# A change to a kernel

A Trainium2 kernel in raw Bass. Each change is traced through the code before it is run; then its result is given, and at the end why.

## The inputs

From the reference program:

~~~python
D_MODEL = 1024
BATCH = 1
SEQ = 512
DEPTH = 2
HEAD_DIM = 64
N_HEADS = D_MODEL // HEAD_DIM
BRANCH_WIDTH = N_HEADS * HEAD_DIM
N_MIXERS = 2
DILATED_PAIRS = ((128, 1), (512, 4), (2048, 16))
N_DIL_GROUPS = len(DILATED_PAIRS)
T5_BUCKETS = 32
T5_MAX_DISTANCE = 1024
GRID_W = 64
NA_ROWS = 8
NA_COLS = 16
NA_COL_BLOCK = 16
NA_SLAB = NA_COL_BLOCK + NA_COLS
RMS_EPS = 1e-6
NEG_INF = -1e30
N_A_LAYERS = (DEPTH + N_MIXERS - 1) // N_MIXERS
N_B_LAYERS = DEPTH // N_MIXERS
A_IN_COLS = N_DIL_GROUPS * 3 * BRANCH_WIDTH + BRANCH_WIDTH
B_IN_COLS = 4 * BRANCH_WIDTH
DEPTH_2 = 1
RWKV_HEADS = 8
RWKV_HEAD_DIM = 64
RWKV_WIDTH = RWKV_HEADS * RWKV_HEAD_DIM
DECAY_LORA = 64
ICLR_LORA = 64
GN_EPS = 64e-5
ATT_HEADS = 8
ATT_HEAD_DIM = 64
ATT_WIDTH = ATT_HEADS * ATT_HEAD_DIM
KV_LATENT = 128
IDX_HEADS = 8
IDX_HEAD_DIM = 64
TOPK_MAX = 256
Q_BLOCK = 128
NUM_BUCKETS = 32
MAX_DISTANCE = 128
NORM_EPS = 1e-6
N_SHIFT = 3 * RWKV_WIDTH + DECAY_LORA + ICLR_LORA
def setup_inputs(seed=0):
    out = dict(first_inputs(seed))
    for name, value in second_inputs(seed + 1).items():
        if name != "x":
            out[name + "_2"] = value
    return out
def setup_inputs(seed=0):
    import zlib
    import numpy as np
    out = dict(_drawn_inputs(seed))
    spreads = {}
    factors = {'norm_gain': 8.0,
     'a_q_gain': 8.0,
     'a_k_gain': 8.0,
     't5_bias': 8.0,
     'b_q_gain': 8.0,
     'b_k_gain': 8.0,
     'b_rpb': 7.016,
     'ada_b_2': 5.012,
     'norm_g_2': 4.584,
     'w2_2': 7.31,
     'a0_2': 2.811,
     'k_k_2': 49.984,
     'k_a_2': 4.95,
     'lnx_g_2': 64.0,
     'lnx_b_2': 200.0,
     'kv_norm_g_2': 24.944,
     'w_uk_2': 3.067,
     'rel_bias_2': 42.914,
     'w0_2': 3.783}
    for name, (base, spread) in spreads.items():
        noise = np.random.default_rng([zlib.crc32(name.encode()), seed]).standard_normal(out[name].shape)
        drawn = base * np.exp(spread * noise) if base else spread * noise
        out[name] = __import__('jax').numpy.asarray(drawn.astype(out[name].dtype))
    for name, factor in factors.items():
        out[name] = (out[name] * factor).astype(out[name].dtype)
    return out
~~~

## The kernel

This version passes the check below. Parts that the changes do not touch are left out, as marked.

~~~python
from contextlib import ExitStack
import numpy as np
import concourse.bass as bass
from concourse import mybir
F32 = mybir.dt.float32
F32R = mybir.dt.float32r
ALU = mybir.AluOpType
ACT = mybir.ActivationFunctionType
P = 128
SEQ = 512
D = 1024
KT = D // P
HEADS = 16
HD = 64
PAIRS = HEADS // 2
EPS = 1e-6
MODS = 3 * KT
ADA_SLOTS = 3
BH = 3
NEG = -1e30
HUGE = 3e38
LN_EXP_SET = "natural_log_exp_and_others"
T5_BUCKETS = 32
REL = 256
# ... lines 25 to 32 left out
CH = 64
NCH = SEQ // CH
LEVELS = 6
CONST_COLS = {}
def shape_constants():
# ... lines 38 to 43 left out
    segs = []
    for blk, k0, n in ((0, 0, 256), (1, 0, 384), (3, 256, 256)):
# ... lines 46 to 54 left out
    same = s // CH == t // CH
# ... lines 56 to 63 left out
    for group in (general, parts):
        at = 0
# ... lines 66 to 69 left out
    def buckets_a(rel):
        half, exact = T5_BUCKETS // 2, T5_BUCKETS // 4
# ... lines 72 to 85 left out
        for row in range(A_ROWS):
# ... lines 87 to 106 left out
    T.held = []
    nc.all_engine_barrier()
def col(tile, k):
    return tile[:, k:k + 1]
def stage_in(nc, T, I):
    with ExitStack() as ctx:
        sb = lambda n, s: ctx.enter_context(nc.sbuf_tensor(n, s, F32))
        sem = lambda n: T.sem(n)
# ... lines 115 to 134 left out
        at = {8 * REL: REL}
        with nc.Block() as block:
# ... lines 137 to 186 left out
            def _(act):
# ... lines 188 to 192 left out
                for i in range(2):
                    half = slice(i * D // 2, (i + 1) * D // 2)
# ... lines 195 to 210 left out
                nc.scalar.activation(T.rn[:, :], ps_ss[:, :], ACT.Ln, scale=1.0 / D, bias=T.eps[:, 0:1]).then_inc(s_ln, 1)
                act.wait_ge(s_ln, 1)
                nc.scalar.activation(T.rn[:, :], T.rn[:, :], ACT.Exp, scale=-0.5).then_inc(s_ln, 1)
# ... lines 214 to 224 left out
def add_square(nc, dve, T, sq, squared, added, k):
# ... lines 226 to 228 left out
    nc.vector.tensor_tensor(T.rn[:, :], T.rn[:, :], sq[:, k % 2, :], ALU.add).then_inc(added, 1)
def split_product(nc, out, lh, ll, rh, rl, first, last):
    nc.tensor.matmul(out, lh, rl, start=first, stop=False)
    nc.tensor.matmul(out, ll, rh, start=False, stop=False)
    return nc.tensor.matmul(out, lh, rh, start=False, stop=last)
def attention_layer(nc, T, I, L):
    G = L.groups
    NQK = 2 * G
    GATE = NQK
    UNITS = NQK + 1 + (2 if L.turn_v else 4)
    NR = NQK + (2 if L.turn_v else 1)
    VB = 0 if L.turn_v else G
    RING = L.ring
# ... lines 242 to 248 stand in the diff
    w_out = I[L.w_out][0].rearrange("(k p) n -> p k n", p=P)
    X, Y, HH, HL = L.x, L.y, T.HH, T.HL
    N_RING = NR * PAIRS + KT
    order = [("ring", n) for n in range(RING)]
    feed = {}
    for p in range(PAIRS):
        for u in range(UNITS):
# ... lines 256 to 265 left out
    place = {b: n for n, b in enumerate(order)}
    def wait_slot_free(eng, b):
        if b[0] == "v":
            if b[1]:
                eng.wait_ge(s_proj, UNITS * b[1])
        elif b[1] >= RING:
            p, u = divmod(b[1] - RING, NR)
            if p < PAIRS:
                eng.wait_ge(s_proj, UNITS * p + u + 1)
            else:
                eng.wait_ge(s_op, b[1] - RING - NR * PAIRS + 1)
    def slot_of(b):
        return RING + b[2] if b[0] == "v" else b[1] % RING
    def block_src(b):
        if b[0] == "v":
            c0 = L.w_cols(NR + b[2], b[1])
            return w_in[:, :, c0:c0 + P]
        p, i = divmod(b[1], NR)
        if p < PAIRS:
            return w_in[:, :, L.w_cols(i, p):L.w_cols(i, p) + P]
        m = b[1] - NR * PAIRS
        return w_out[:, :, m * P:(m + 1) * P]
    with ExitStack() as ctx:
        sb = lambda n, s: ctx.enter_context(nc.sbuf_tensor(f"{name}_{n}", s, F32))
        pb = lambda n, s: ctx.enter_context(nc.psum_tensor(f"{name}_{n}", s, F32))
        rb = lambda n, s: ctx.enter_context(nc.sbuf_tensor(f"{name}_{n}", s, F32R))
        sem = lambda n: T.sem(f"{name}_{n}")
        raw = sb("w_raw", [P, RAW, KT, P])
        wh, wl = rb("w_high", [P, RING + VB, KT, P]), rb("w_low", [P, RING + VB, KT, P])
        qk = sb("qk", [P, 2, NQK, SEQ])
        vt = sb("v", [P, 2, 4, VW])
        gate = sb("gate", [P, 2, SEQ])
        sq = sb("sq", [P, 2, SEQ])
        sqh, sql = rb("sq_high", [P, SEQ]), rb("sq_low", [P, SEQ])
        gtmp = sq[:, 0, :]
        rn = sb("rn", [P, SEQ])
# ... lines 302 to 309 stand in the diff
        total = sb("total", [P, 2])
        inv = sb("inv", [P, 2])
        if L.turn_v:
            vfm = sb("v_feature_major", [P, SEQ])
        if L.masked:
            raw_bias = sb("raw_bias", [P, BH, L.raw_cols])
# ... lines 316 to 318 left out
            ada_w = sb("ada_w", [P, ADA_SLOTS, D])
            ada_sum = sb("ada_sum", [P, 3, D])
            s_as = sem("ada_summed")
            cvec, cact, adab = sb("cvec", [P, KT]), sb("cact", [P, KT]), sb("adab", [P, MODS])
            ps_mod = pb("mod", [P, 512])
# ... lines 324 to 332 stand in the diff
        s_wh, s_wl = sem("w_high"), sem("w_low")
        s_hh, s_yh = sem("h_high"), sem("y_high")
        s_yl = sem("y_low")
        s_bias = [sem(f"bias{i}") for i in range(BH)]
        s_bm = sem("bias_masked")
        s_nsq, s_nss, s_nln, s_nr, s_ht, s_h = sem("nsq"), sem("nss"), sem("nln"), sem("nr"), sem("ht"), sem("h")
        s_g, s_acc = sem("gains_ready"), sem("squares_added")
        s_proj, s_pf = sem("projected"), sem("proj_free")
        s_sq, s_ss, s_ln, s_r = sem("squared"), sem("sum_sq"), sem("ln"), sem("r")
        s_sqh, s_sql = sem("sq_high"), sem("sq_low")
        s_ge, s_gs = sem("gate_exp"), sem("gate_step")
# ... lines 344 to 351 stand in the diff
        @block.sync
        def _(sp):
            def load(n):
# ... lines 355 to 357 left out
            with nc.allow_non_contiguous_dma(reason="per-feature gains, once"):
                for half in range(2):
                    for n, (src, gi) in enumerate(L.gain_src):
                        sp.dma_start(gains[half * HD:(half + 1) * HD, n:n + 1], src(gi)).then_inc(s_small, 16)
            if L.masked:
                sp.dma_start(T.band[:, :], I["k_band"]).then_inc(s_band, 16)
                with nc.allow_non_contiguous_dma(reason="per-feature vectors, once"):
                    for dst, src, k in ((cvec, I["c_2"][0], KT), (adab, I["ada_b_2"][0], MODS)):
# ... lines 366 to 370 left out
        def _(pe):
            def sum_squares(p, u):
                n = NQK * p + u
# ... lines 374 to 378 left out
            def project(p, u):
                n = UNITS * p + u
                if n >= 2:
                    pe.wait_ge(s_pf, n - 1)
                out = ps_proj[:, n % 2, :]
                if u < NR:
                    b = ("ring", NR * p + u)
                    pe.wait_ge(s_wl, place[b] + 1)
                    i = slot_of(b)
                    for k in range(KT):
                        if n == 0:
                            pe.wait_ge(s_h, k + 1)
                        mm = split_product(nc, out, wh[:, i, k, :], wl[:, i, k, :], HH[:, k, :], HL[:, k, :], k == 0,
                                           k == KT - 1)
                        if k == 3 and 1 <= u <= NQK:
                            sum_squares(p, u - 1)
                elif L.turn_v:
                    pe.wait_ge(s_pf, UNITS * p + NQK + 2)
                    for c in range(4):
                        mm = nc.tensor.transpose(out[:, c * P:(c + 1) * P], vfm[:, c * P:(c + 1) * P], T.ident)
                else:
                    c = u - GATE - 1
                    if c == 0:
                        pe.wait_ge(s_wl, place["v", p, G - 1] + 1)
                    cs = slice(c * P, (c + 1) * P)
                    for k in range(KT):
                        mm = split_product(nc, out[:, 0:VW].rearrange("p (g n) -> p g n", g=G),
# ... lines 406 to 457 stand in the diff
                if k == 0:
                    pe.wait_ge(s_wl, place[b] + 1)
                    if m == 0:
                        pe.wait_ge(s_pf, UNITS * PAIRS)
# ... lines 462 to 469 left out
            def early_out(k):
                for m in range(EARLY):
                    out_product(m, k)
            def modulate(n):
                if n == 0:
                    pe.wait_ge(s_as, MODS)
                mm = nc.tensor.matmul(ps_mod[:, n:n + 1], ada_sum[:, n // KT, n % KT * P:(n % KT + 1) * P],
                                      T.ones[:, 0:1], start=True, stop=True)
                if n == MODS - 1:
# ... lines 479 to 502 stand in the diff
                if m >= EARLY:
                    for k in range(KT):
                        out_product(m, k)
            pe.wait_ge(s_ln, NQK * PAIRS)
# ... lines 507 to 509 left out
        def _(act):
            nc.scalar.preload_act_table_set(LN_EXP_SET)
            def load_bias(head):
                act.dma_start((raw_bias if L.masked else bias)[:, head % BH, :], L.bias_ap(head))\
                    .then_inc(s_bias[head % BH], 16)
# ... lines 515 to 520 left out
            for k in range(KT):
                act.wait_ge(s_ht, k + 1)
                nc.scalar.activation(HH[:, k, :], logits[:, k % 2, 0:SEQ], ACT.Copy).then_inc(s_hh, 1)
# ... lines 524 to 527 left out
            for head in range(BH):
                load_bias(head)
            def inv_norm(p, u):
                n = NQK * p + u
                act.wait_ge(s_ss, n + 1)
                if n:
                    act.wait_ge(s_pf, UNITS * p + u if u else UNITS * (p - 1) + NQK)
                nc.scalar.activation(rn[:, :], ps_ss[:, :], ACT.Ln, scale=1.0 / HD, bias=T.eps[:, 0:1]).then_inc(s_ln, 1)
                act.wait_ge(s_ln, n + 1)
                nc.scalar.activation(rn[:, :], rn[:, :], ACT.Exp, scale=-0.5).then_inc(s_r, 1)
            def after_projection(p, u):
                act.wait_ge(s_proj, UNITS * p + u + 1)
                if u < NQK:
                    n = NQK * p + u
                    if n >= 2:
                        act.wait_ge(s_sql, n - 1)
                    if p and u == 0:
                        act.wait_ge(s_pf, UNITS * (p - 1) + GATE + 1)
                    nc.scalar.activation(sq[:, u % 2, :], ps_proj[:, (UNITS * p + u) % 2, :], ACT.Square).then_inc(s_sq, 1)
                    act.wait_ge(s_sq, n + 1)
                    if n:
                        act.wait_ge(s_ss, n)
                    nc.scalar.activation(sqh[:, :], sq[:, u % 2, :], ACT.Copy).then_inc(s_sqh, 1)
                if u == GATE:
                    if p:
                        act.wait_ge(s_pf, UNITS * (p - 1) + GATE + 1)
                    act.wait_ge(s_sql, NQK * p + NQK - 1)
# ... lines 555 to 583 stand in the diff
            if L.masked:
                act.wait_ge(s_cin, 32)
                nc.scalar.activation(cact[:, :], cvec[:, :], ACT.Exp, scale=-1.0).then_inc(s_ce, 1)
            for u in range(UNITS):
                if 1 <= u <= NQK:
                    inv_norm(0, u - 1)
                after_projection(0, u)
# ... lines 591 to 611 stand in the diff
                    split_high(order[first_free + m])
                act.wait_ge(s_xn, m + 1)
                if m == 0:
                    act.wait_ge(s_pf, UNITS * PAIRS)
# ... lines 616 to 619 left out
            nc.scalar.activation(T.rn[:, :], ps_ss[:, :], ACT.Ln, scale=1.0 / D, bias=T.eps[:, 0:1]).then_inc(s_nln, 1)
            act.wait_ge(s_nln, 1)
            nc.scalar.activation(T.rn[:, :], T.rn[:, :], ACT.Exp, scale=-0.5).then_inc(s_nr, 1)
        @block.gpsimd
        def _(pool):
# ... lines 625 to 629 left out
            def mask(head):
                pool.wait_ge(s_bias[head % BH], 16 * (head // BH + 1))
                if head >= BH:
                    q, h = divmod(head - BH, 2)
                    pool.wait_ge(s_l2, SLOTS * q + SLOTS - 1 + h)
                for c0, w, r0, m0 in L.mask_plan:
                    nc.gpsimd.tensor_tensor(bias[:, head % BH, c0:c0 + w], raw_bias[:, head % BH, r0:r0 + w],
                                            T.band[:, m0:m0 + w], ALU.add).then_inc(s_bm, 1)
# ... lines 638 to 665 left out
        def _(dve):
# ... lines 667 to 677 left out
            dve.wait_ge(s_small, 16 * 2 * NQK)
            for n in range(0, NQK, 2):
                nc.vector.tensor_scalar(col(gains, n), col(gains, n), HD ** -0.5, None, ALU.mult).then_inc(s_g, 1)
            dve.wait_ge(s_g, G)
            def take(p, u):
                n = UNITS * p + u
                src = ps_proj[:, n % 2, :]
                d = p % 2
                if u < NQK:
                    dve.wait_ge(s_r, NQK * p + u + 1)
                    if u % 2 == 0:
                        out = qk[:, d, u, :].rearrange("p (r j) -> p r j", j=P)[:, :, ::-1]
                        v = lambda x: x.rearrange("p (r j) -> p r j", j=P)
                        nc.vector.scalar_tensor_tensor(out=out, in0=v(src), scalar=col(gains, u), in1=v(rn[:, :]),
                                                       op0=ALU.mult, op1=ALU.mult).then_inc(s_pf, 1)
                    else:
                        nc.vector.scalar_tensor_tensor(out=qk[:, d, u, :], in0=src, scalar=col(gains, u), in1=rn[:, :],
                                                       op0=ALU.mult, op1=ALU.mult).then_inc(s_pf, 1)
                elif u == GATE:
                    dve.wait_ge(s_ge, p + 1)
                    nc.vector.tensor_scalar(gtmp, gtmp, 1.0, None, ALU.add).then_inc(s_gs, 1)
                    dve.wait_ge(s_gs, 2 * p + 1)
                    nc.vector.reciprocal(gtmp, gtmp).then_inc(s_gs, 1)
                    dve.wait_ge(s_gs, 2 * p + 2)
                    nc.vector.tensor_tensor(gate[:, d, :], src, gtmp, ALU.mult).then_inc(s_pf, 1)
                elif L.turn_v:
                    dve.wait_ge(s_proj, n + 1)
                    out = vfm[:, :] if u == GATE + 1 else vt[:, d, :, :].rearrange("p c n -> p (c n)")
                    nc.vector.tensor_copy(out, src).then_inc(s_pf, 1)
# ... lines 707 to 714 stand in the diff
                else:
                    dve.wait_ge(s_bias[head % BH], 16 * (head // BH + 1))
                dve.wait_ge(s_S, A + 1)
# ... lines 718 to 759 stand in the diff
                nc.vector.tensor_scalar(cact[:, :], cact[:, :], 1.0, None, ALU.add).then_inc(s_c, 1)
                dve.wait_ge(s_c, 1)
                nc.vector.reciprocal(cact[:, :], cact[:, :]).then_inc(s_c, 1)
                dve.wait_ge(s_c, 2)
# ... lines 764 to 789 stand in the diff
                        dve.wait_ge(s_c, 3)
                        nc.vector.tensor_scalar(into, rows, col(cact, 0), None, ALU.mult).then_inc(s_as, 1)
                    else:
                        dve.wait_ge(s_as, n - 2)
                        nc.vector.scalar_tensor_tensor(out=into, in0=rows, scalar=col(cact, n // 3), in1=into,
                                                       op0=ALU.mult, op1=ALU.add).then_inc(s_as, 1)
            if L.masked:
                dve.wait_ge(s_mod, 1)
                nc.vector.tensor_tensor(T.mod[:, :], ps_mod[:, 0:MODS], adab[:, :], ALU.add)
            for m in range(KT):
                dve.wait_ge(s_op, m + 1)
                out, i0, i1 = L.reorder(L.x_out[:, m, :], ps_proj[:, m % 2, :], X[:, m, :])
                nc.vector.tensor_tensor(out, i0, i1, ALU.add).then_inc(s_xn, 1)
# ... lines 803 to 805 left out
def layer_a(T, I):
    L = Space()
    L.name, L.index, L.groups = "a", 0, 3
# ... lines 809 to 815 stand in the diff
    L.gain_src = [((lambda g: I["a_q_gain"][0, g].rearrange("(d o) -> d o", o=1)) if t == 0 else
                   (lambda g: I["a_k_gain"][0, g].rearrange("(d o) -> d o", o=1)), g)
                  for g in range(3) for t in range(2)]
# ... lines 819 to 826 stand in the diff
    def reorder(out, psum, x):
        o = out.rearrange("p (j c r) -> p c r j", j=16, c=4, r=8)
        v = lambda a: a.rearrange("p (c r j) -> p c r j", c=4, r=8, j=16)
        return o, v(psum), v(x)
    L.reorder = reorder
    return L
def layer_b(T, I):
    L = Space()
    L.name, L.index, L.groups = "b", 1, 1
# ... lines 836 to 853 stand in the diff
                                  ap=[[8, 16], [B_Y * 8, 8], [1, 384]])
    def reorder(out, psum, x):
# ... lines 856 to 858 left out
    L.reorder = reorder
    return L
class Ring:
    def __init__(self, nc, T, name, tile, blocks):
# ... lines 863 to 865 left out
        for n, pieces in enumerate(blocks):
# ... lines 867 to 873 left out
    def at(self, n):
# ... lines 875 to 877 left out
C_COLS = dict(pr=0, pk=512, pv=1024, wdad=1536, za=1664, q=2176, ckv=2688, zb=2816, qi=3328, ki=3840, wi=3904,
# ... lines 879 to 883 left out
def modulated_projections(nc, T, I):
    X, HH, HL = T.X0, T.HH, T.HL
    with ExitStack() as ctx:
        sb = lambda n, s: ctx.enter_context(nc.sbuf_tensor(f"m_{n}", s, F32))
        pb = lambda n, s: ctx.enter_context(nc.psum_tensor(f"m_{n}", s, F32))
        sem = lambda n: T.sem(f"m_{n}")
# ... lines 890 to 913 left out
        for kind in ("ckv", "ki", "qi"):
            n = 4 if kind == "qi" else 1
            for j in range(n):
                plan.append((kind, TILE0[kind] + j))
                c0 = C_COLS[kind] + j * P
# ... lines 919 to 1040 left out
def sparse_attention(nc, T, I):
# ... lines 1042 to 1045 left out
    with ExitStack() as ctx:
        sb = lambda n, s: ctx.enter_context(nc.sbuf_tensor(f"s_{n}", s, F32))
        pb = lambda n, s: ctx.enter_context(nc.psum_tensor(f"s_{n}", s, F32))
        sem = lambda n: T.sem(f"s_{n}")
        wuk, wuv = sb("wuk", [P, 512]), sb("wuv", [P, 512])
        rb = lambda n, s: ctx.enter_context(nc.sbuf_tensor(f"s_{n}", s, F32R))
        kt, vt = sb("kt", [P, 4, SEQ]), sb("vt", [P, 4, 512])
# ... lines 1053 to 1058 left out
        now, before = sb("now", [P, 2, SEQ]), T.Y[:, 2:4, :]
# ... lines 1060 to 1062 left out
        logits, probs, pt = sb("logits", [P, 2, SEQ]), sb("probs", [P, 2, SEQ]), sb("pt", [P, 4, P])
        relu = probs
        peak, total, inv = sb("peak", [P, 2]), sb("total", [P, 2]), sb("inv", [P, 2])
        ytok = T.rn[:, 0:2 * P].rearrange("p (n t) -> p n t", t=P)
        ps_p = pb("proj", [P, 2, 512])
        ps_s = pb("scores", [P, 2, 512])
        ps_a = ps_s
        ps_pt = pb("turned", [P, 512])
        ps_o, ps_y = pb("o", [P, 512]), pb("y", [P, 512])
# ... lines 1072 to 1076 left out
        s_S, s_l, s_exp, s_T, s_pt, s_O, s_rc, s_o, s_YT, s_y = (
            sem(n) for n in ("scores", "logits", "probs", "turned", "pt", "o", "inv", "o_kept", "y_turned", "y_kept"))
# ... lines 1079 to 1095 left out
        def _(sp):
            def load(u):
                c0 = plan[u][2]
# ... lines 1099 to 1112 left out
        def _(pe):
# ... lines 1114 to 1139 left out
            for n, (i, h) in enumerate(index):
                w = (i + 1) * P
                hp = slice(h % 2 * HD, (h % 2 + 1) * HD)
# ... lines 1143 to 1150 left out
            for g in range(NUN + 4):
                if g < NUN:
                    i, h = units[g]
                    hp = slice(h % 2 * HD, (h % 2 + 1) * HD)
# ... lines 1155 to 1187 left out
        def _(act):
# ... lines 1189 to 1198 left out
            def take(u):
                kind, tile, _ = plan[u]
                src = ps_p[:, u % 2, :]
                act.wait_ge(s_proj, u + 1)
                if kind == "q":
                    v = lambda a: a.rearrange("p (r j) -> p r j", j=P)
                    nc.scalar.activation(v(T.tile(tile))[:, :, ::-1], v(src), ACT.Copy, scale=HD ** -0.5).then_inc(s_pt_k, 1)
                else:
                    n = u - 4
                    if n == 0:
                        act.wait_ge(s_onemu, 1)
                        act.wait_ge(s_zero, 1)
                    if n >= 2:
                        act.wait_ge(s_mix, n - 1)
                    nc.scalar.activation(now[:, n % 2, :], src, ACT.Copy, scale=col(one_mu, tile))
                    nc.scalar.activation(before[:, n % 2, 1:SEQ], src[:, 0:SEQ - 1], ACT.Copy,
                                         scale=col(mu, tile)).then_inc(s_pt_k, 1)
                if u + SPLIT < NU:
                    split_high(u + SPLIT)
# ... lines 1218 to 1227 left out
            for g in range(NUN + 1):
                if g < NUN:
# ... lines 1230 to 1234 left out
                    nc.scalar.activation(probs[:, g % 2, 0:w], logits[:, g % 2, 0:w], ACT.Exp, scale=-1.0,
                                         bias=col(peak, g % 2), accum_out=col(total, g % 2)).then_inc(s_exp, 1)
# ... lines 1237 to 1280 left out
        def _(dve):
# ... lines 1282 to 1335 left out
            at = 0
# ... lines 1337 to 1356 left out
def recurrent(nc, T, I):
# ... lines 1358 to 1361 left out
    STEPS = [("mt", "v"), ("nt", "v"), ("pq", "v"), ("at", "s"), ("bt", "s"), ("kt", "s"), ("vt", "s"), ("m0", "v")]
# ... lines 1363 to 1367 left out
    per = {e: sum(HB for _, x in STEPS if x == e) for e in "vs"}
    where = {name: i for i, (name, _) in enumerate(STEPS)}
    BANKS = 4
    with ExitStack() as ctx:
        sb = lambda n, s: ctx.enter_context(nc.sbuf_tensor(f"r_{n}", s, F32))
        pb = lambda n, s: ctx.enter_context(nc.psum_tensor(f"r_{n}", s, F32))
        sem = lambda n: T.sem(f"r_{n}")
        bd = {n: sb("bd_" + n, [P, NCH, P]) for n in ("a", "b", "k", "bh", "kh", "v")}
        mt, nt, X, XT, Z, vt = (sb(n, [P, NCH, P]) for n in ("mt", "nt", "x", "xt", "z", "vt"))
        qt = sb("qt", [P, NCH, CH])
        xat, gg, bt, kc = (sb(n, [P, 2, NCH, P]) for n in ("xat", "gg", "bt", "kc"))
        ptm = sb("pt", [P, 2, NCH, CH])
# ... lines 1380 to 1389 left out
        T.before, T.upto, T.pairs = part("before"), part("upto"), part("pairs")
        T.levels = part("levels").rearrange("p (n t) -> p n t", t=P)
# ... lines 1392 to 1437 left out
        def _(pe):
# ... lines 1439 to 1458 left out
            def matrices(p, i, half):
                name = STEPS[i][0]
                n = step_no(p, name, half)
                bank = ps_m[n % BANKS]
# ... lines 1463 to 1580 left out
        def _(pool):
# ... lines 1582 to 1602 left out
            def prepare(p):
                g = nc.gpsimd
                carry = lambda c: hkeep(p - 2, c) if p >= 2 else None
                ch = lambda x: x[:, :].rearrange("p (c n) -> p c n", n=CH)
# ... lines 1607 to 1662 left out
        def _(act):
# ... lines 1664 to 1699 left out
            def take(p, i, half):
                name, e = STEPS[i]
                if e != "s":
                    return
                n = step_no(p, name, half)
                bank = ps_m[n % BANKS]
                d, cs = p % 2, slice(4 * half, 4 * half + 4)
                act.wait_ge(s_m, n + 1)
                dst = {"at": xat, "bt": bt, "kt": kc, "nv": gg, "kv": kc, "gg": gg, "xa": xat}.get(name)
                if name == "at" and half == 0 and p >= 2:
                    act.wait_ge(s_ym, NCH * (p - 1))
                if name == "vt":
                    out, src = vt[:, cs, :], bank[:, :, :]
                elif name == "qv":
                    out, src = T.Y[:, p, 4 * half * CH:4 * (half + 1) * CH].rearrange("p (c n) -> p c n", n=CH), bank[:, :, 0:CH]
                else:
                    out, src = dst[:, d, cs, :], bank[:, :, :]
                nc.scalar.activation(out, src, ACT.Copy).then_inc(s_take["s"], 1)
# ... lines 1718 to 1728 left out
            for p in range(NP):
                act.wait_ge(s_gn, NP + p + 1)
                nc.scalar.activation(t[p][:, :], ps_m[p].rearrange("p a b -> p (a b)"), ACT.Ln, scale=1.0 / HD,
                                     bias=geps[:, 0:1]).then_inc(s_gs, 1)
# ... lines 1733 to 1735 left out
        def _(dve):
# ... lines 1737 to 1760 left out
            def take(p, i, half):
# ... lines 1762 to 1765 left out
                bank = ps_m[n % BANKS]
# ... lines 1767 to 1841 left out
def merge(nc, T, I, out):
    X, HH, HL, Y = T.X0, T.HH, T.HL, T.Y
    BANKS = 6
    SPLIT = 3
    with ExitStack() as ctx:
        sb = lambda n, s: ctx.enter_context(nc.sbuf_tensor(f"f_{n}", s, F32))
        pb = lambda n, s: ctx.enter_context(nc.psum_tensor(f"f_{n}", s, F32))
        sem = lambda n: T.sem(f"f_{n}")
# ... lines 1850 to 1864 left out
        s_proj, s_exp, s_step, s_take = sem("projected"), sem("exp"), sem("step"), sem("taken")
        s_y, s_m = sem("gated"), sem("merged")
# ... lines 1867 to 1869 left out
        s_sq, s_ss, s_ln, s_r, s_o, s_turn, s_tok = (
# ... lines 1871 to 1880 left out
        for j in range(8):
            c0 = (C_COLS["za"] + j * P) if j < 4 else (C_COLS["zb"] + (j - 4) * P)
# ... lines 1883 to 1909 left out
        def _(pe):
# ... lines 1911 to 1925 left out
            for n in range(8):
                r, half = n // 2, n % 2
# ... lines 1928 to 2052 left out
def build(nc, I, out):
# ... lines 2054 to 2056 left out
    with ExitStack() as ctx:
        sb = lambda n, s: ctx.enter_context(nc.sbuf_tensor(n, s, F32))
        T = Space()
        T.held = []
        def sem(name):
            T.held.append(nc.alloc_semaphore(name=name))
            return T.held[-1]
        T.sem = sem
        T.stored = nc.alloc_semaphore(name="stored")
        T.consts = sb("consts", [P, CONST_COLS["all"][1]])
        part = lambda n: T.consts[:, CONST_COLS[n][0]:CONST_COLS[n][0] + CONST_COLS[n][1]]
        T.ident, T.ones, T.pair_ones = part("ident"), part("ones"), part("pair_ones")
        T.X0, T.Y = sb("X0", [P, KT, SEQ]), sb("Y", [P, KT, SEQ])
        T.HH, T.HL = (ctx.enter_context(nc.sbuf_tensor(n, [P, KT, SEQ], F32R)) for n in ("h_high", "h_low"))
        T.pair_ones_r = ctx.enter_context(nc.sbuf_tensor("pair_ones_r", [P, P], F32R))[:, :]
        T.eps = sb("eps", [P, 1])
        T.norm_gain = sb("norm_gain", [P, 3, KT])
        T.rn = sb("rn", [P, SEQ])
        T.mod, T.wi = sb("mod", [P, MODS]), sb("wi", [P, 32])
        T.causal = part("causal")
# ... lines 2077 to 2099 left out
    arrays, I = {}, {}
# ... lines 2101 to 2103 left out
        I[name] = nc.dram_tensor(f"in_{name}_dram", a.shape, _mybir.dt.from_np(a.dtype), kind="ExternalInput").ap()
# ... lines 2105 to 2108 left out
~~~

## The check

Each version is built for the chip and then run in the instruction-level simulator with its race detector on. The run must end, and the outputs must be finite and agree with the reference within bounds. A version can fail by a data race, a semaphore race, a deadlock, NaN or inf, wrong values, a read of memory that it has not written, or a refusal by the build. The simulator fills memory that was never written with NaN and refuses most reads of bytes that still belong to an earlier tile.

## Change 1, to the kernel above

~~~diff
--- before.py
+++ after.py
@@ -242,7 +242,8 @@
     RAW = L.raw
     SLOTS = 8
     EARLY = 2
-    N_ATT = PAIRS * SLOTS
+    ROWS = 4
+    STEPS = PAIRS * ROWS
     VW = G * P
     name = L.name
     w_in = I[L.w_in][0].rearrange("(k p) n -> p k n", p=P)
@@ -302,8 +303,7 @@
         bias = sb("bias", [P, BH, L.bias_cols])
         logits = sb("logits", [P, 2, max(L.max_cols, SEQ)])
         probs = sb("probs", [P, 2, L.max_cols])
-        pt = sb("pt", [P, L.max_cols // P, P])
-        ytok = sb("ytok", [P, 2, P])
+        pt = sb("pt", [P, 2, L.max_cols // P, P])
         gains = sb("gains", [P, NQK])
         ngain = T.norm_gain[:, L.index, :]
         peak = sb("peak", [P, 4])
@@ -324,9 +324,8 @@
             s_cin, s_ce, s_c, s_mod = sem("c_in"), sem("c_exp"), sem("c_step"), sem("mod")
             s_ada = [sem(f"ada{i}") for i in range(ADA_SLOTS)]
         ps_proj = pb("proj", [P, 2, 512])
-        ps_s = pb("scores", [P, L.score_cols])
+        ps_s = pb("scores", [P, L.score_banks, 512])
         ps_pt = pb("turned", [P, 2, 512])
-        ps_o = pb("o", [P, 512])
         ps_ss = pb("ss", [P, 512])
         s_small = sem("gains_in")
         s_w = [sem(f"w{i}") for i in range(RAW)]
@@ -344,8 +343,8 @@
         s_S, s_l1, s_l2 = sem("scores_ready"), sem("peak_a"), sem("logits_ready")
         s_exp = sem("probs_ready")
         s_Ta, s_Tb, s_pa, s_pbk = sem("turned_a"), sem("turned_b"), sem("pt_a"), sem("pt_b")
-        s_O, s_rc, s_o = sem("o_ready"), sem("inv_ready"), sem("o_kept")
-        s_YT, s_y = sem("y_turned"), sem("y_kept")
+        s_O, s_rc, s_pn = sem("o_ready"), sem("inv_ready"), sem("probs_normal")
+        s_y = sem("y_kept")
         s_op, s_xn = sem("out_proj"), sem("x_new")
         in_slot = [[u for u in range(UNITS) if L.at[u] == s] for s in range(SLOTS)]
         block = ctx.enter_context(nc.Block())
@@ -406,52 +405,47 @@
                                            HH[:, k, cs], HL[:, k, cs], wh[:, RING:, k, :], wl[:, RING:, k, :], k == 0,
                                            k == KT - 1)
                 mm.then_inc(s_proj, 1)
-            def scores(p, a):
-                A, r, h, d = SLOTS * p + a, a // 2, a % 2, p % 2
-                if a == 0:
+            def scores(t):
+                p, r = divmod(t, ROWS)
+                if r == 0:
                     pe.wait_ge(s_pf, UNITS * p + NQK)
-                if A:
-                    pe.wait_ge(s_l2, A)
-                hp = slice(h * HD, (h + 1) * HD)
-                for c0, kt, k0, w in L.score_plan[r]:
-                    mm = nc.tensor.matmul(ps_s[:, c0:c0 + w], qk[hp, d, 2 * kt, r * P:(r + 1) * P],
-                                          qk[hp, d, 2 * kt + 1, k0:k0 + w], start=True, stop=True)
-                mm.then_inc(s_S, 1)
-            def turn(p, a):
-                A, r = SLOTS * p + a, a // 2
-                pe.wait_ge(s_exp, A + 1)
+                if t:
+                    pe.wait_ge(s_l2, 2 * t)
+                for h, bank, c0, kt, k0, w, final in L.score_plan[r]:
+                    hp = slice(h * HD, (h + 1) * HD)
+                    mm = nc.tensor.matmul(ps_s[:, bank, c0:c0 + w], qk[hp, p % 2, 2 * kt, r * P:(r + 1) * P],
+                                          qk[hp, p % 2, 2 * kt + 1, k0:k0 + w], start=True, stop=True)
+                    if final:
+                        mm.then_inc(s_S, 1)
+            def turn(t, h):
+                A, r = 2 * t + h, t % ROWS
+                pe.wait_ge(s_pn, A + 1)
                 n = len(L.chunks[r])
-                if A:
-                    pe.wait_ge(s_pa, A)
-                    pe.wait_ge(s_pbk, A)
-                split = (n + 1) // 2
-                for c in range(split):
-                    mm = nc.tensor.transpose(ps_pt[:, 0, c * P:(c + 1) * P], probs[:, A % 2, c * P:(c + 1) * P], T.ident)
-                mm.then_inc(s_Ta, 1)
-                for c in range(split, n):
-                    mm = nc.tensor.transpose(ps_pt[:, 1, (c - split) * P:(c - split + 1) * P],
-                                             probs[:, A % 2, c * P:(c + 1) * P], T.ident)
+                if A >= L.turn_lag:
+                    pe.wait_ge(s_pa, A - L.turn_lag + 1)
+                    pe.wait_ge(s_pbk, A - L.turn_lag + 1)
+                for c in range(n):
+                    bank, c0 = L.turn_at(h, c)
+                    mm = nc.tensor.transpose(ps_pt[:, bank, c0:c0 + P], probs[:, h, c * P:(c + 1) * P], T.ident)
+                    if c == L.act_chunks(n) - 1:
+                        mm.then_inc(s_Ta, 1)
                 mm.then_inc(s_Tb, 1)
-            def apply_v(p, a):
-                A, r, h, d = SLOTS * p + a, a // 2, a % 2, p % 2
-                if a == 0:
+            def apply_v(t):
+                p, r = divmod(t, ROWS)
+                if r == 0:
                     pe.wait_ge(s_pf, UNITS * (p + 1))
-                pe.wait_ge(s_pa, A + 1)
-                pe.wait_ge(s_pbk, A + 1)
-                if A:
-                    pe.wait_ge(s_o, A)
-                if A >= 3:
-                    pe.wait_ge(s_y, (A - 1) // 2)
+                pe.wait_ge(s_pa, 2 * t + 2)
+                pe.wait_ge(s_pbk, 2 * t + 2)
+                if t >= 2:
+                    pe.wait_ge(s_y, t - 1)
+                bank, c0 = L.o_at(t)
                 ch = L.chunks[r]
                 for c, (vtile, vg) in enumerate(ch):
-                    mm = nc.tensor.matmul(ps_o[:, 0:HD], pt[:, c, :],
-                                          vt[:, d, vtile, vg * P + h * HD:vg * P + (h + 1) * HD],
-                                          start=(c == 0), stop=(c == len(ch) - 1))
+                    for h in range(2):
+                        mm = nc.tensor.matmul(ps_pt[h * HD:(h + 1) * HD, bank, c0:c0 + P],
+                                              vt[:, p % 2, vtile, vg * P + h * HD:vg * P + (h + 1) * HD], pt[:, h, c, :],
+                                              start=(c == 0), stop=(c == len(ch) - 1))
                 mm.then_inc(s_O, 1)
-            def turn_y(p, r):
-                n = 4 * p + r
-                pe.wait_ge(s_o, min(2 * n + 3, N_ATT))
-                nc.tensor.transpose(ps_o[:, P:2 * P], ytok[:, r % 2, :], T.ident).then_inc(s_YT, 1)
             def out_product(m, k):
                 b = ("ring", NR * PAIRS + m)
                 i = slot_of(b)
@@ -479,24 +473,25 @@
                     mm.then_inc(s_mod, 1)
             for u in range(UNITS):
                 project(0, u)
-            for g in range(N_ATT + 4):
-                if g < N_ATT:
-                    scores(g // SLOTS, g % SLOTS)
-                if 1 <= g <= N_ATT:
-                    turn((g - 1) // SLOTS, (g - 1) % SLOTS)
-                if 2 <= g <= N_ATT + 1:
-                    apply_v((g - 2) // SLOTS, (g - 2) % SLOTS)
-                if g < N_ATT - SLOTS:
-                    for u in in_slot[g % SLOTS]:
-                        project(g // SLOTS + 1, u)
-                elif g < N_ATT:
-                    if L.masked:
-                        for n in range(3 * (g % SLOTS), 3 * (g % SLOTS) + 3):
-                            modulate(n)
-                    if g % SLOTS >= 2:
-                        early_out(g % SLOTS - 2)
-                if g >= 4 and g % 2 == 0 and (g - 4) // 2 < 4 * PAIRS:
-                    turn_y((g - 4) // 8, (g - 4) // 2 % 4)
+            for t in range(STEPS + 1):
+                p, r = divmod(t, ROWS)
+                if t < STEPS:
+                    scores(t)
+                for half in range(2):
+                    slot = 2 * r + half
+                    if t:
+                        turn(t - 1, half)
+                    if p < PAIRS - 1:
+                        for u in in_slot[slot]:
+                            project(p + 1, u)
+                    elif t < STEPS:
+                        if L.masked:
+                            for n in range(3 * slot, 3 * slot + 3):
+                                modulate(n)
+                        if slot >= 2:
+                            early_out(slot - 2)
+                if t:
+                    apply_v(t - 1)
             for k in range(KT - 2, KT):
                 early_out(k)
             for m in range(KT):
@@ -555,29 +550,29 @@
                     nc.scalar.activation(gtmp, ps_proj[:, (UNITS * p + u) % 2, :], ACT.Exp, scale=-1.0).then_inc(s_ge, 1)
                 for b in feed[p, u]:
                     split_high(b)
-            def exps(p, a):
-                A = SLOTS * p + a
-                n = sum(w for _, _, _, w in L.score_plan[a // 2])
+            def exps(t, h):
+                A, p, r = 2 * t + h, t // ROWS, t % ROWS
+                n = P * len(L.chunks[r])
                 act.wait_ge(s_l2, A + 1)
                 if A >= 2:
                     act.wait_ge(s_Tb, A - 1)
-                    act.wait_ge(s_rc, A - 1)
-                nc.scalar.activation(probs[:, A % 2, 0:n], logits[:, A % 2, 0:n], ACT.Exp, scale=-1.0,
-                                     bias=col(peak, 2 * (A % 2) + 1), accum_out=col(total, A % 2)).then_inc(s_exp, 1)
-                if a >= SLOTS - 2 and 2 * p + a % 2 + BH < HEADS:
-                    load_bias(2 * p + a % 2 + BH)
+                nc.scalar.activation(probs[:, h, 0:n], logits[:, h, 0:n], ACT.Exp, scale=-1.0,
+                                     bias=col(peak, 2 * h + 1), accum_out=col(total, h)).then_inc(s_exp, 1)
+                if r == ROWS - 1 and 2 * p + h + BH < HEADS:
+                    load_bias(2 * p + h + BH)
             def y_high(k):
                 act.wait_ge(s_y, 4 * (k + 1))
                 if k == 0:
                     act.wait_ge(s_proj, UNITS * PAIRS)
                 nc.scalar.activation(HH[:, k, :], Y[:, k, :], ACT.Copy).then_inc(s_yh, 1)
-            def keep_pt(p, a):
-                A = SLOTS * p + a
-                split = (len(L.chunks[a // 2]) + 1) // 2
+            def keep_pt(t, h):
+                A = 2 * t + h
+                n = L.act_chunks(len(L.chunks[t % ROWS]))
+                bank, c0 = L.turn_at(h, 0)
                 act.wait_ge(s_Ta, A + 1)
-                if A:
-                    act.wait_ge(s_O, A)
-                nc.scalar.activation(pt[:, 0:split, :], ps_pt[:, 0, 0:split * P].rearrange("p (c n) -> p c n", n=P),
+                if t:
+                    act.wait_ge(s_O, t)
+                nc.scalar.activation(pt[:, h, 0:n, :], ps_pt[:, bank, c0:c0 + n * P].rearrange("p (c n) -> p c n", n=P),
                                      ACT.Copy).then_inc(s_pa, 1)
             def load_ada(n):
                 act.dma_start(ada_w[:, n % ADA_SLOTS, :], ada[:, n // 3, n % 3, :]).then_inc(s_ada[n % ADA_SLOTS], 16)
@@ -591,21 +586,25 @@
             if L.masked:
                 for n in range(ADA_SLOTS):
                     load_ada(n)
-            for g in range(N_ATT + 4):
-                if g < N_ATT:
-                    exps(g // SLOTS, g % SLOTS)
-                if 1 <= g <= N_ATT:
-                    keep_pt((g - 1) // SLOTS, (g - 1) % SLOTS)
-                if g < N_ATT - SLOTS:
-                    for u in in_slot[g % SLOTS]:
-                        if 1 <= u <= NQK:
-                            inv_norm(g // SLOTS + 1, u - 1)
-                        after_projection(g // SLOTS + 1, u)
-                if N_ATT - SLOTS <= g < N_ATT - 1:
-                    y_high(g - N_ATT + SLOTS)
-                if L.masked and g % 2 == 0 and g and ADA_SLOTS + g // 2 - 1 < MODS:
-                    act.wait_ge(s_as, g // 2)
-                    load_ada(ADA_SLOTS + g // 2 - 1)
+            for t in range(STEPS + 1):
+                p, r = divmod(t, ROWS)
+                if t < STEPS:
+                    exps(t, 0)
+                    exps(t, 1)
+                for half in range(2):
+                    slot = 2 * r + half
+                    if t:
+                        keep_pt(t - 1, half)
+                    if p < PAIRS - 1:
+                        for u in in_slot[slot]:
+                            if 1 <= u <= NQK:
+                                inv_norm(p + 1, u - 1)
+                            after_projection(p + 1, u)
+                    elif t < STEPS and slot < KT - 1:
+                        y_high(slot)
+                if L.masked and t and ADA_SLOTS + t - 1 < MODS:
+                    act.wait_ge(s_as, t)
+                    load_ada(ADA_SLOTS + t - 1)
             y_high(KT - 1)
             for m in range(KT):
                 if first_free + m < len(order):
@@ -707,8 +706,8 @@
                 else:
                     dve.wait_ge(s_proj, n + 1)
                     nc.vector.tensor_copy(vt[:, d, u - GATE - 1, :], src[:, 0:VW]).then_inc(s_pf, 1)
-            def soft_peak(p, a):
-                A, r, h, d = SLOTS * p + a, a // 2, a % 2, p % 2
+            def soft_peak(t, h):
+                A, p, r = 2 * t + h, t // ROWS, t % ROWS
                 head = 2 * p + h
                 if L.masked:
                     dve.wait_ge(s_bm, 3 * (head + 1))
@@ -718,42 +717,37 @@
                 if A >= 2:
                     dve.wait_ge(s_exp, A - 1)
                 segs = L.bias_plan[r]
-                last = col(peak, 2 * (A % 2) + 1)
-                for n, (c0, w, b0) in enumerate(segs):
+                first, last = col(peak, 2 * h), col(peak, 2 * h + 1)
+                for n, (banks, c0, w, l0, b0) in enumerate(segs):
                     final = n == len(segs) - 1
                     if n:
                         dve.wait_ge(s_l1, A + 1)
                     nc.vector.tensor_tensor_reduce(
-                        logits[:, A % 2, c0:c0 + w], ps_s[:, c0:c0 + w], bias[:, head % BH, b0:b0 + w], -1.0,
-                        HUGE if n == 0 else col(peak, 2 * (A % 2)), ALU.add, ALU.min,
-                        last if final else col(peak, 2 * (A % 2))).then_inc(s_l2 if final else s_l1, 1)
-            def invert(p, a):
-                A = SLOTS * p + a
+                        logits[:, h, l0:l0 + w], ps_s[:, banks[h], c0[h]:c0[h] + w], bias[:, head % BH, b0:b0 + w], -1.0,
+                        HUGE if n == 0 else first, ALU.add, ALU.min,
+                        last if final else first).then_inc(s_l2 if final else s_l1, 1)
+            def normal(t, h):
+                A = 2 * t + h
+                n = P * len(L.chunks[t % ROWS])
                 dve.wait_ge(s_exp, A + 1)
-                if A >= 2:
-                    dve.wait_ge(s_o, A - 1)
-                nc.vector.reciprocal(col(inv, A % 2), col(total, A % 2)).then_inc(s_rc, 1)
-            def keep_pt(p, a):
-                A = SLOTS * p + a
-                n = len(L.chunks[a // 2])
-                split = (n + 1) // 2
+                nc.vector.reciprocal(col(inv, h), col(total, h)).then_inc(s_rc, 1)
+                dve.wait_ge(s_rc, A + 1)
+                nc.vector.tensor_scalar(probs[:, h, 0:n], probs[:, h, 0:n], col(inv, h), None, ALU.mult).then_inc(s_pn, 1)
+            def keep_pt(t, h):
+                A = 2 * t + h
+                n = len(L.chunks[t % ROWS])
+                n0 = L.act_chunks(n)
+                bank, c0 = L.turn_at(h, n0)
                 dve.wait_ge(s_Tb, A + 1)
-                if A:
-                    dve.wait_ge(s_O, A)
-                nc.vector.tensor_copy(pt[:, split:n, :], ps_pt[:, 1, 0:(n - split) * P].rearrange("p (c n) -> p c n", n=P))\
-                    .then_inc(s_pbk, 1)
-            def keep_o(p, a):
-                A, r, h = SLOTS * p + a, a // 2, a % 2
-                dve.wait_ge(s_O, A + 1)
-                dve.wait_ge(s_rc, A + 1)
-                if A >= 4:
-                    dve.wait_ge(s_YT, (A - 2) // 2)
-                nc.vector.tensor_scalar(ytok[:, r % 2, h * HD:(h + 1) * HD], ps_o[:, 0:HD], col(inv, A % 2), None,
-                                        ALU.mult).then_inc(s_o, 1)
-            def keep_y(p, r):
-                n = 4 * p + r
-                dve.wait_ge(s_YT, n + 1)
-                nc.vector.tensor_tensor(Y[:, p, r * P:(r + 1) * P][:, ::-1], ps_o[:, P:2 * P],
+                if t:
+                    dve.wait_ge(s_O, t)
+                nc.vector.tensor_copy(pt[:, h, n0:n, :],
+                                      ps_pt[:, bank, c0:c0 + (n - n0) * P].rearrange("p (c n) -> p c n", n=P)).then_inc(s_pbk, 1)
+            def keep_y(t):
+                p, r = divmod(t, ROWS)
+                bank, c0 = L.o_at(t)
+                dve.wait_ge(s_O, t + 1)
+                nc.vector.tensor_tensor(Y[:, p, r * P:(r + 1) * P][:, ::-1], ps_pt[:, bank, c0:c0 + P],
                                         gate[:, p % 2, r * P:(r + 1) * P][:, ::-1], ALU.mult).then_inc(s_y, 1)
             if L.masked:
                 dve.wait_ge(s_ce, 1)
@@ -764,26 +758,28 @@
                 nc.vector.tensor_tensor(cact[:, :], cact[:, :], cvec[:, :], ALU.mult).then_inc(s_c, 1)
             for u in range(UNITS):
                 take(0, u)
-            for g in range(N_ATT + 4):
-                if g < N_ATT:
-                    soft_peak(g // SLOTS, g % SLOTS)
-                if 1 <= g <= N_ATT:
-                    invert((g - 1) // SLOTS, (g - 1) % SLOTS)
-                    keep_pt((g - 1) // SLOTS, (g - 1) % SLOTS)
-                if 2 <= g <= N_ATT + 1:
-                    keep_o((g - 2) // SLOTS, (g - 2) % SLOTS)
-                if g < N_ATT - SLOTS:
-                    for u in in_slot[g % SLOTS]:
-                        if u and not (L.turn_v and u == UNITS - 1):
-                            take(g // SLOTS + 1, u - 1)
-                        if L.turn_v and u == UNITS - 2:
-                            take(g // SLOTS + 1, u)
-                    if g % SLOTS == SLOTS - 1:
-                        take(g // SLOTS + 1, UNITS - 1)
-                if g >= 4 and g % 2 == 0 and (g - 4) // 2 < 4 * PAIRS:
-                    keep_y((g - 4) // 8, (g - 4) // 2 % 4)
-                if L.masked and g % 2 == 1 and g // 2 < MODS:
-                    n = g // 2
+            for t in range(STEPS + 1):
+                p, r = divmod(t, ROWS)
+                if t < STEPS:
+                    soft_peak(t, 0)
+                    soft_peak(t, 1)
+                for half in range(2):
+                    if t:
+                        keep_pt(t - 1, half)
+                    if p < PAIRS - 1:
+                        for u in in_slot[2 * r + half]:
+                            if u and not (L.turn_v and u == UNITS - 1):
+                                take(p + 1, u - 1)
+                            if L.turn_v and u == UNITS - 2:
+                                take(p + 1, u)
+                    if t < STEPS:
+                        normal(t, half)
+                if p < PAIRS - 1 and r == ROWS - 1:
+                    take(p + 1, UNITS - 1)
+                if t:
+                    keep_y(t - 1)
+                if L.masked and t < MODS:
+                    n = t
                     dve.wait_ge(s_ada[n % ADA_SLOTS], 16 * (n // ADA_SLOTS + 1))
                     rows, into = ada_w[:, n % ADA_SLOTS, :], ada_sum[:, n % 3, :]
                     if n < 3:
@@ -809,7 +805,7 @@
     L.w_in, L.w_out = "a_w_in", "a_w_out"
     L.x, L.y, L.x_out = T.X0, T.Y, T.Y
     L.ring, L.raw, L.v_after, L.turn_v = 3, 2, [1, 3, 5], False
-    L.score_cols = 1024
+    L.score_banks, L.turn_lag = 3, 1
     width = HEADS * HD
     L.w_cols = lambda i, p: ((i // 2 * 3 + i % 2) * width if i < 6 else 9 * width if i == 6
                              else ((i - 7) * 3 + 2) * width) + p * P
@@ -819,8 +815,13 @@
     L.at = [0, 0, 1, 2, 3, 3, 4, 5, 6, 6, 7]
     L.masked = False
     L.bias_cols, L.max_cols = A_BIAS, 768
-    L.score_plan = [[(0, 0, 0, 512), (512, 1, r * P, P), (640, 2, r * P, P)] for r in range(4)]
-    L.bias_plan = [[(0, 512, (3 - r) * P), (512, 256, 7 * P)] for r in range(4)]
+    L.score_plan = [[(0, 0, 0, 0, 0, 256, False), (1, 2, 256, 1, r * P, P, False), (1, 2, 384, 2, r * P, P, False),
+                     (0, 0, 256, 0, 256, 256, False), (1, 1, 0, 0, 0, 256, False), (0, 2, 0, 1, r * P, P, False),
+                     (0, 2, P, 2, r * P, P, True), (1, 1, 256, 0, 256, 256, True)] for r in range(4)]
+    L.bias_plan = [[((0, 1), (0, 0), 512, 0, (3 - r) * P), ((2, 2), (0, 256), 256, 512, 7 * P)] for r in range(4)]
+    L.act_chunks = lambda n: 4
+    L.turn_at = lambda h, c: (c // 4, c % 4 * P)
+    L.o_at = lambda t: (1, 256 + t % 2 * P)
     L.chunks = [[(c, 0) for c in range(4)] + [(r, 1), (r, 2)] for r in range(4)]
     L.bias_ap = lambda h: bass.AP(tensor=I["scr_a"].tensor, offset=h * A_ROWS * REL,
                                   ap=[[1, P], [REL, A_ROWS], [1, P]])
@@ -836,18 +837,22 @@
     L.w_in, L.w_out = "b_w_in", "b_w_out"
     L.x, L.y, L.x_out = T.Y, T.X0, T.X0
     L.ring, L.raw, L.v_after, L.turn_v = 3, 3, [], True
-    L.score_cols = 512
+    L.score_banks, L.turn_lag = 2, 2
     width = HEADS * HD
     L.w_cols = lambda i, p: (0, 1, 3, 2)[i] * width + p * P
     L.gain_src = [(lambda g: I["b_q_gain"][0].rearrange("(d o) -> d o", o=1), 0),
                   (lambda g: I["b_k_gain"][0].rearrange("(d o) -> d o", o=1), 0)]
-    L.at = [0, 1, 2, 4, 6]
+    L.at = [0, 2, 4, 6, 7]
     L.masked = True
     L.bias_cols, L.raw_cols, L.max_cols = B_MASK, 384, 384
     spans = [(0, 256), (0, 384), (P, 384), (256, 256)]
     seg0 = [0, 256, 256, 640]
-    L.score_plan = [[(0, 0, k0, w)] for k0, w in spans]
-    L.bias_plan = [[(0, w, s0)] for (k0, w), s0 in zip(spans, seg0)]
+    L.score_plan = [[(h, h, n * P, 0, k0 + n * P, P, n == w // P - 1) for n in range(w // P) for h in range(2)]
+                    for k0, w in spans]
+    L.bias_plan = [[((0, 1), (0, 0), w, 0, s0)] for (k0, w), s0 in zip(spans, seg0)]
+    L.act_chunks = lambda n: (n + 1) // 2
+    L.turn_at = lambda h, c: (h, c * P)
+    L.o_at = lambda t: (t % 2, 384)
     L.chunks = [[(k0 // P + c, 0) for c in range(w // P)] for k0, w in spans]
     L.mask_plan = [(0, 256, P, 0), (256, 384, 0, 256), (640, 256, 0, 640)]
     L.bias_ap = lambda h: bass.AP(tensor=I["scr_b"].tensor, offset=h * 8 * B_Y * 8,
~~~

### Trace

1. The diff, hunk by hunk.
 - Constants: `N_ATT` goes; `ROWS = 4` and `STEPS = PAIRS * ROWS` = 32 come.
 - SBUF: `pt` becomes `[P, 2, max_cols // P, P]`, and `ytok` goes.
 - PSUM: `ps_s` becomes `[P, score_banks, 512]`, and `ps_o` goes. Its results move into `ps_pt`.
 - Semaphores: `s_pn` is added; `s_o` and `s_YT` go.
 - PE: `scores(t)` covers both heads, `turn(t, h)` is throttled by `L.turn_lag`, `apply_v(t)` writes feature-major output, and `turn_y` is gone. The driver runs t = 0..32.
 - ACT: `exps(t, h)` drops the `s_rc` wait, `keep_pt(t, h)` is re-indexed, and there is a new driver.
 - DVE: `soft_peak`, `normal` (replaces `invert`), `keep_pt`, `keep_y`, and a new driver. `keep_o` is gone.
 - Layer a: `score_banks, turn_lag = 3, 1`, new plans, `turn_at`, `o_at`, `act_chunks`.
 - Layer b: `2, 2`, a new `L.at`, new plans.

2. PSUM space. Layer a: `ps_proj` 2 + `ps_s` 3 + `ps_pt` 2 + `ps_ss` 1 = 8 banks. Layer b: 2 + 2 + 2 + 1, plus `ps_mod` 1 = 8. Both fit exactly. In SBUF, `pt` grows by 6 * 128 * 4 = 3072 bytes in layer a and `ytok` returns 1024. The growth is 2 KiB and the total cannot be formed from the printed lines.

3. Scores in layer a. Head 0 writes bank 0 (0..511) and bank 2 (0..255). Head 1 writes bank 1 (0..511) and bank 2 (256..511). The head-0 `True` entry is seventh. The only matmul after it goes to bank 1, while `soft_peak(t, 0)` reads banks 0 and 2, so these do not meet. `pe.wait_ge(s_l2, 2 * t)` holds the next step's writes behind both reads. The segment widths are 512 and 256, total 768 = 6 * P, which matches `n = P * len(L.chunks[r])`.

4. `apply_v` shapes. The stationary operand is `vt` [128, 64] and the moving operand is `pt[:, h, c, :]` [128, 128]. The output is 64 partitions at h * 64 by 128 columns. The two interleaved accumulation groups share a bank but lie in quadrants 0-1 and 2-3. The Trainium skill's PSUM page says a `first_mm` clears only the quadrants it writes, so the groups keep their sums. The result is already feature-major, as `keep_y` needs, and normalization has moved into `normal`. The values are right if the order holds.

5. Does the order hold at the first trips of layer a? At t = 0, PE issues `scores(0)`, which gives `s_S` = 2. DVE runs `soft_peak(0, 0)` and `soft_peak(0, 1)`, so `s_l2` = 2. ACT runs `exps(0, 0)` and `exps(0, 1)`; A is 0 and 1, so the `s_Tb` wait is skipped, and `s_exp` = 2. No engine runs `turn` or `keep_pt`, because all are under `if t:`. DVE then runs `normal(0, 0)` and `normal(0, 1)`, so `s_pn` = 2. The projections of slots 0 and 1 go between. At the end of t = 0, `s_Ta` = `s_Tb` = `s_pa` = `s_pbk` = 0.

6. The t = 1 trip on PE. `scores(1)` waits `s_l2` >= 2, which is met. `turn(0, 0)` has A = 0: `pe.wait_ge(s_pn, A + 1)` is met, and `if A >= L.turn_lag` is 0 >= 1, false, so there is no throttle. It increments `s_Ta` to 1 and `s_Tb` to 1. Slot 2's projection follows. `turn(0, 1)` has A = 1: 1 >= 1 is true, so `pe.wait_ge(s_pa, A - L.turn_lag + 1)` asks for `s_pa` >= 1. Who raises it? Only ACT's `keep_pt`, in its `.then_inc(s_pa, 1)`, and the first raise is `keep_pt(0, 0)`.

7. The t = 1 trip on ACT, in program order: `exps(t, 0)`, `exps(t, 1)`, then `keep_pt(t - 1, 0)`.
 - `exps(1, 0)`: A = 2. `s_l2` >= 3 comes from `soft_peak(1, 0)`, and `act.wait_ge(s_Tb, A - 1)` asks for 1, given by `turn(0, 0)`. It passes.
 - `exps(1, 1)`: A = 3. `s_l2` >= 4 comes from `soft_peak(1, 1)`, whose `s_exp` >= 2 is met. Then `s_Tb` >= 2 is needed.
 - The second `s_Tb` increment is the last instruction of `turn(0, 1)`.

8. Can anything break that loop? `turn(0, 1)` waits for `keep_pt(0, 0)` on ACT. `keep_pt(0, 0)` stands behind `exps(1, 1)` in the same ACT stream. `exps(1, 1)` waits for `turn(0, 1)`. `s_Tb` is incremented in `turn` alone and `s_pa` in ACT's `keep_pt` alone. A wait in a stream holds all that follows it there; the skill's PSUM page calls the ScalarE queue strict FIFO. No timing avoids the cycle.

9. The old code checked against it. Old `exps` at A waited `s_Tb` >= A - 1, so `turn(A - 2)` had to be finished, and `keep_pt` for A - 1 followed each `exps`. The old `turn(A - 2)` needed `s_pa` >= A - 2, whose last raise ACT had already issued one iteration earlier. The pairing of two `exps` ahead of any `keep_pt` removes that slack.

10. Layer b with `turn_lag` 2. `turn(0, 1)` skips the wait, as 1 >= 2 is false. At t = 2, `turn(1, 1)` has A = 3 and asks `s_pa` >= 2, given by `keep_pt(0, 1)` during t = 1. There is no cycle here, so the fault belongs to lag 1 in layer a.

11. Other places, briefly. In layer b, `turn_at` puts all of a head's chunks in bank h. ACT's `keep_pt` may start on `s_Ta` while PE still writes later chunks of that bank, and DVE's `keep_pt` may read it beside ACT. The PSUM page names these as collisions. In layer a, `keep_y(t - 1)` reads bank 1 while `turn(t, 0)` may write chunks 4 and 5 there, since `normal(t, 0)` precedes `keep_y(t - 1)` on DVE. Is either met first? The layer a case needs an `apply_v`, which stands after `turn(0, 1)` on PE; layer b comes after layer a. Neither is reached.

12. Does DVE stall before PE reaches this point? At t = 1 it runs both `soft_peak`s. `keep_pt(0, 0)` waits `s_Tb` >= 1, met, and skips `s_O`. It proceeds through `take` and `normal(1, 0)`, then stops in `keep_pt(0, 1)` on `s_Tb` >= 2. It adds nothing that could release the other two.

13. Weighing. The cycle among PE, ACT and then DVE is certain on every schedule and falls in the second attention step of layer a. The unordered accesses to shared `ps_pt` banks are real but lie behind it. The forecast is a deadlock, with PE in `turn(0, 1)` on `s_pa` and ACT in `exps(1, 1)` on `s_Tb`.

Verdict before the run: it deadlocks (chance of passing: 2 in 100).

### Result

The version failed with a data race.

~~~text
PsumBankConflict: PSUM bank conflict (core 0): PE WRITE(a_scores) and the earlier PE WRITE(a_scores) both use PSUM bank 4, partitions 0-31, and nothing orders them: the earlier instruction is PE instruction #320 and engine PE is only synchronized with PE instructions through #269. PSUM collision: two Tensor Engine matmuls from different row tiles (stationary operands at SBUF partitions 64 and 0, tiling mode 64x128) write the same PSUM bank quadrant (partitions 0-127 and 0-127) without ordering. The PE array runs different row tiles of one tiling mode concurrently; on trn2 this is NRT error 1004 (PSUM_COLLISION) at 4 or more fp32 columns per matmul and silently wrong sums at 1-2 columns.
Prior Instruction I-753 :  PE Matmult out=[dt.float32@a_scores_set+1408:[[1536, 128], [1, 128]]] in=[dt.float32@a_qk_set+395776:[[6144, 64], [1, 128]], dt.float32@a_qk_set+395264:[[6144, 64], [1, 128]]] start_tensor_calc=True stop_tensor_calc=True tile_size=(64, 128) tile_position=(64, 0) 
Current Instruction I-756 :  PE Matmult out=[dt.float32@a_scores_set+1024:[[1536, 128], [1, 128]]] in=[dt.float32@a_qk_set+1536:[[6144, 64], [1, 128]], dt.float32@a_qk_set+1024:[[6144, 64], [1, 128]]] start_tensor_calc=True stop_tensor_calc=True tile_size=(64, 128) tile_position=(0, 0) 
~~~

## Trying a fix

The message names two PE writes of `a_scores`: element 1408 (bank 2 of `ps_s`, column 384) from partition 64, then element 1024 (bank 2, column 0) from partition 0. They are head 1's `(1, 2, 384, ...)` and head 0's `(0, 2, 0, ...)` in layer a's new `L.score_plan`. Step 3 checked reads only; queue order does not separate row tiles. Three banks hold both heads' 1536 columns exactly, so a PE completion wait or an explicit drain must part the writes; head 0 stays last for `soft_peak`. Behind it lie the deadlock of steps 6 to 8 and step 11's bank conflicts. This repair also puts `exps(t, 1)` behind slot `2 * r`, `turn(t, 0)` behind `keep_y(t - 1)`, and ACT and DVE in separate banks in layer b, here with lag 1.

~~~diff
--- before.py
+++ after.py
@@ -345,4 +345,5 @@
         s_Ta, s_Tb, s_pa, s_pbk = sem("turned_a"), sem("turned_b"), sem("pt_a"), sem("pt_b")
         s_O, s_rc, s_pn = sem("o_ready"), sem("inv_ready"), sem("probs_normal")
+        s_sh = sem("shared_bank")
         s_y = sem("y_kept")
         s_op, s_xn = sem("out_proj"), sem("x_new")
@@ -414,11 +415,17 @@
                 for h, bank, c0, kt, k0, w, final in L.score_plan[r]:
                     hp = slice(h * HD, (h + 1) * HD)
+                    if bank == 2 and c0 == 0:
+                        pe.wait_ge(s_sh, t + 1)
                     mm = nc.tensor.matmul(ps_s[:, bank, c0:c0 + w], qk[hp, p % 2, 2 * kt, r * P:(r + 1) * P],
                                           qk[hp, p % 2, 2 * kt + 1, k0:k0 + w], start=True, stop=True)
                     if final:
                         mm.then_inc(s_S, 1)
+                    elif bank == 2 and c0 == 384:
+                        mm.then_inc(s_sh, 1)
             def turn(t, h):
                 A, r = 2 * t + h, t % ROWS
                 pe.wait_ge(s_pn, A + 1)
+                if t and h == 0:
+                    pe.wait_ge(s_y, t)
                 n = len(L.chunks[r])
                 if A >= L.turn_lag:
@@ -589,9 +596,8 @@
             for t in range(STEPS + 1):
                 p, r = divmod(t, ROWS)
-                if t < STEPS:
-                    exps(t, 0)
-                    exps(t, 1)
                 for half in range(2):
                     slot = 2 * r + half
+                    if t < STEPS:
+                        exps(t, half)
                     if t:
                         keep_pt(t - 1, half)
@@ -838,5 +844,5 @@
     L.x, L.y, L.x_out = T.Y, T.X0, T.X0
     L.ring, L.raw, L.v_after, L.turn_v = 3, 3, [], True
-    L.score_banks, L.turn_lag = 2, 2
+    L.score_banks, L.turn_lag = 2, 1
     width = HEADS * HD
     L.w_cols = lambda i, p: (0, 1, 3, 2)[i] * width + p * P
@@ -851,7 +857,7 @@
                     for k0, w in spans]
     L.bias_plan = [[((0, 1), (0, 0), w, 0, s0)] for (k0, w), s0 in zip(spans, seg0)]
-    L.act_chunks = lambda n: (n + 1) // 2
-    L.turn_at = lambda h, c: (h, c * P)
-    L.o_at = lambda t: (t % 2, 384)
+    L.act_chunks = lambda n: 1
+    L.turn_at = lambda h, c: (min(c, 1), max(c - 1, 0) * P)
+    L.o_at = lambda t: (1, 256 + t % 2 * P)
     L.chunks = [[(k0 // P + c, 0) for c in range(w // P)] for k0, w in spans]
     L.mask_plan = [(0, 256, P, 0), (256, 384, 0, 256), (640, 256, 0, 640)]
~~~

`s_sh` reaches t + 1 when head 1's second bank-2 matmul completes, so head 0's row tile starts afterwards. `keep_pt(t - 1, 0)` now precedes `exps(t, 1)`, which breaks the cycle, and `s_y` orders `keep_y(t - 1)` before `turn(t, 0)`. Layer b's ACT reads only bank 0 and DVE only bank 1. PSUM space is unchanged; one semaphore is added where two had gone and one come. The left-out Pool order is the main risk, but its counts are unchanged, so a pass is likely. Chance of passing: 77 in 100.

The patched version passed the check.

The pass bears out the wait on `s_sh`: on PE, head 0's bank-2 writes now follow head 1's completed ones. This cures the fault, though the patched version was not run on a chip. No run tested the `exps`, `s_y` and layer b hunks alone. Layer b gives up its lag of 2 and its bank per head. `apply_v`'s wait on `s_y` is now redundant. "its counts are unchanged" guesses at left-out Pool lines.

## Why change 1 failed

The deciding rule is in the message: two row tiles of one tiling mode may not write one bank quadrant without ordering. The earlier kernel kept one head per `scores` call, behind `pe.wait_ge(s_l2, A)`.

The hazard class is real on trn2. No run shows whether this pair overlaps on a chip: two 256-column matmuls stand between, head 0's into bank 0 and head 1's into bank 1, which gives spacing but no ordering.

The trace in hindsight. Step 3 fell short. It listed both heads in bank 2, then tested PE against the DVE reads ("these do not meet") and never PE against PE. `hp = slice(h * HD, (h + 1) * HD)` as the contraction partitions puts the heads in two row tiles. Step 4 applied quadrant care only to `apply_v`, whose heads differ in column tile.

The cycle of steps 6 to 8 holds on the printed code but was not run, because the conflict comes inside the first `scores(0)`. Step 13 ranked it first for lack of the earlier fault. The patched version removes it by moving `exps(t, half)` into the loop over halves, so that `keep_pt(t - 1, 0)` and the projections of slot `2 * r` precede `exps(t, 1)`.

Step 11's hazards, which no run reached, are ordered in the patched version by `pe.wait_ge(s_y, t)` in `turn` and by layer b's new `turn_at`, `act_chunks`, `o_at` and lag.

Step 9 holds: the raise of `s_pa` to A - 2 came in iteration A - 2, one before `turn(A - 2)` and two before `exps` at A.

The cycle of steps 6 to 8 needs lag 1, as step 10 found, but in layer a there is a second one that does not. At t = 4 `project(2, 1)` calls `sum_squares(2, 0)`, which needs the squares of `after_projection(2, 0)`; on ACT that stood behind `exps(4, 1)`, which waits for `turn(3, 1)`, later on PE. This is why the projections of slot `2 * r` must also precede `exps(t, 1)`. The waits in `sum_squares` are left out of the listing, so this rests on what it must read.

Step 12 is false on where DVE stops. In layer a slot 2 holds u = 3, so after `keep_pt(0, 0)` DVE calls `take(1, 2)`, which waits for `s_r` >= 9. The ninth raise is in `inv_norm(1, 2)`, which stands behind `exps(1, 1)` on ACT, so DVE would stop there, before `normal(1, 0)` and `keep_pt(0, 1)`. The cycle between PE and ACT is unchanged.

To carry over. When a change lets matmuls from different row tiles of one tiling mode (fewer than 128 contraction partitions, different start partitions) write one PSUM bank quadrant, check that a completion wait, direct or through another engine, or an explicit drain orders each such pair, since issue order does not keep row tiles apart.
